# Adaptive-norm block: MLA and forgetting attention, gated merge, PEER expert retrieval

A Trainium2 kernel in raw Bass, and a series of changes to it. Each change is traced through the code, then its result is given.

SP streams the 223 weight blocks of `wstream` through the four slots of `ring`: `w_in[r]` announces a block and `w_used[r]` returns the slot once PE has read it. PE projects, scores and merges eight MLA heads and eight forgetting-attention heads through eight PSUM banks, while ACT and DVE empty those banks and hand them back through counters such as `ada_free`, `proj_free`, `mg_free` and `o_ok`. Pool stores the caches, gathers each head's values into `vh` and loads `aug_q` and `aug_k` for each forgetting head. In the expert phase Pool gathers rows of `peer_u` into `ring` and rows of `peer_v` into `vring` by indirect DMA, DVE reduces the first against `h2_tok`, ACT applies Gelu and builds diagonals, and PE accumulates the second into banks 0 to 3. Semaphore counts, together with drains within an engine, carry this order.

## The inputs

The reference program's inputs, by name, type and shape:

~~~text
x_prompt: float32 [1, 512, 2048]
x_sample: float32 [1, 32, 2048]
c_prompt: float32 [1, 2048]
c_sample: float32 [1, 2048]
cache_mla_latent: float32 [1, 1, 128, 512]
cache_mla_krope: float32 [1, 1, 128, 64]
cache_fox_k: float32 [1, 1, 128, 8, 128]
cache_fox_v: float32 [1, 1, 128, 8, 128]
cache_fox_logf: float32 [1, 1, 128, 8]
w_ada: float32 [1, 2048, 12288]
b_ada: float32 [1, 12288]
norm1_g: float32 [1, 2048]
w_in: float32 [1, 2048, 9288]
fox_fbias: float32 [1, 8]
kv_norm_g: float32 [1, 512]
w_ukv: float32 [1, 512, 2048]
w_o_mla: float32 [1, 1024, 2048]
w_o_fox: float32 [1, 1024, 2048]
w_out: float32 [1, 2048, 2048]
norm2_g: float32 [1, 2048]
peer_wq: float32 [1, 2048, 2048]
peer_keys1: float32 [1, 128, 128]
peer_keys2: float32 [1, 128, 128]
peer_u: float32 [1, 16384, 2048]
peer_v: float32 [1, 16384, 2048]
final_g: float32 [2048]
~~~

## The kernel

This version passes the check below. Parts that the changes do not touch are left out, as marked.

~~~python
import numpy as np
import concourse.bass as bass
from concourse import mybir
from contextlib import ExitStack
D, TP, TS, PAST = 2048, 512, 32, 128
T = TP + TS
P = 128
KC = D // P
NH, HD, ROPE, LORA = 8, 128, 64, 512
NKEY = T + PAST
QT = TP // P
NT = QT + 1
HALF = T // 2
KHALF = NKEY // 2
CHUNK = 64
EPS = 1e-6
NEG = -1e30
SC_MLA = float(HD + ROPE) ** -0.5
SC_FOX = float(HD) ** -0.5
PH, NK, TOPK = 8, 128, 16
SLOTS = PH * TOPK
RING = 4
FB = 8
GR = 4
N_MOD = 6 * KC
ADA_A = 2 * KC
CKV, KRF, FOXV, MLAV = 4, 1, 8, 2
B_CKV = ADA_A
B_KRF = B_CKV + CKV
B_MLAV = B_KRF + KRF
B_MLA = B_MLAV + MLAV
B_FOXV = B_MLA + 4 * NH
B_FOX = B_FOXV + FOXV
B_MERGE = B_FOX + 4 * NH
B_OUT = B_MERGE + 4 * KC
B_WQ = B_OUT + 2 * KC
NB = B_WQ + KC
S_AT = [(2, 0), (3, 0), (2, 128), (4, 0), (3, 256)]
S_W = [128 * (t + 1) for t in range(QT)] + [TS + PAST]
P_AT = [0, 128, 384, 768, 1280]
P_W = P_AT[-1] + S_W[-1]
PT_AT = [0, 512, 896, 1152]
PT_S = 1280
PT_W = PT_S + 2 * TS
def rows(t):
    return P if t < QT else TS
def const_layout():
    names = [("ident", P), ("stack", P), ("band", TP), ("mask_mla", P), ("mask_fox", P), ("iota", TOPK),
             ("cos", T), ("sin", T), ("ones", P), ("zeros", P)]
    at, out = 0, {}
    for n, w in names:
        out[n] = (at, w)
        at += w
    return out, at
def build(nc, wstream, x_t, c_t, b_ada, g1, g2, kvg, final_g, fbias, lat_cache, kr_cache, kf_cache, vf_cache,
          logf_cache, keys, peer_u, peer_v, aug_ones, consts, outs):
    F32, U32 = mybir.dt.float32, mybir.dt.uint32
    ACT, ALU, AX = mybir.ActivationFunctionType, mybir.AluOpType, mybir.AxisListType
    (y_p, y_s, lat_p, kr_p, kf_p, vf_p, lf_p, lat_s, kr_s, kf_s, vf_s, lf_s) = outs
    clay, cw = const_layout()
    aug_q_dram = nc.dram_tensor("aug_q", (NH, 2, T), F32).ap()
    aug_k_dram = nc.dram_tensor("aug_k", (NH, 2, NKEY), F32).ap()
    with ExitStack() as ctx:
        def sb(name, shape, dt=F32):
            return ctx.enter_context(nc.sbuf_tensor(name, shape, dt))
        def sem(name):
            return ctx.enter_context(nc.semaphore(name))
# ... lines 68 to 70 left out
        CW_A = 6 * NH * HD
# ... lines 72 to 80 left out
        def area(name, w, p=P):
            return arena[0:p, offs[name]:offs[name] + w]
# ... lines 83 to 109 left out
        def route(name_w, pat=None, dt=None, **kw):
            w = name_w
            x = ring[:, roff[0] // D, roff[0] % D:roff[0] % D + w]
            roff[0] += w
            if dt is not None:
                x = x.bitcast(dt)
            return x.rearrange(pat, **kw) if pat else x
# ... lines 117 to 152 left out
        NS = TP * SLOTS // P + TS * SLOTS // P
# ... lines 154 to 156 left out
        pb = [ctx.enter_context(nc.psum_tensor(f"pb{i}", [P, 512], F32)) for i in range(8)]
# ... lines 158 to 186 left out
        mg_ps, sig_ok = sem("mg_ps"), sem("sig_ok")
        mg_free = [sem(f"mg_free{b}") for b in range(2)]
        x2_ok = sem("x2_ok")
        q_ok, sc_ps, sc_ok = sem("q_ok"), sem("sc_ps"), sem("sc_ok")
        smx_in, smx_ok, route_ok = sem("smx_in"), sem("smx_ok"), sem("route_ok")
        u_in = [sem(f"u_in{r}") for r in range(GR)]
        u_used = [sem(f"u_used{r}") for r in range(GR)]
        v_in = [sem(f"v_in{r}") for r in range(GR)]
        v_used = [sem(f"v_used{r}") for r in range(GR)]
        dg_ok = [sem(f"dg_ok{r}") for r in range(GR)]
        idx_ok = [sem("idx_u_ok"), sem("idx_v_ok")]
        s_clear = sem("s_clear")
        pool_on = sem("pool_on")
        ht_ps, ht_ok = sem("ht_ps"), sem("ht_ok")
        dot_ok, gelu_ok, wt_ok = sem("dot_ok"), sem("gelu_ok"), sem("wt_ok")
        g2_ps, g2_ok = sem("g2_ps"), sem("g2_ok")
        acc_ok, acc_free, x2t_ps, y_pre, y_ss, y_rs, y_ok, y_out, y_rs2 = (
            sem("acc_ok"), sem("acc_free"), sem("x2t_ps"), sem("y_pre"), sem("y_ss"), sem("y_rs"), sem("y_ok"), sem("y_out"), sem("y_rs2"))
        block = ctx.enter_context(nc.Block())
        UB_MLA = 2
        UB_FOX = UB_MLA + 6 * NH
        UB_OUT = UB_FOX + 4 * NH
        UB_WQ = UB_OUT + 2 * KC
        AD_A = KC // 2
        NSMALL = 11
        @block.sync
        def _(sp):
            with sp.Fori(0, NB // RING) as i:
                for r in range(RING):
                    sp.wait_ge(w_used[r], i)
                    sp.dma_start(ring[:, r, :], wstream[i * RING + r]).then_inc(w_in[r], 16)
            for b in range(NB // RING * RING, NB):
                sp.wait_ge(w_used[b % RING], b // RING)
                sp.dma_start(ring[:, b % RING, :], wstream[b]).then_inc(w_in[b % RING], 16)
        @block.tensor
        def _(pe):
            def mm(out, lhsT, rhs, start=True, stop=True):
                return nc.tensor.matmul(out, lhsT, rhs, start=start, stop=stop)
            def tr(out, in_):
                p = in_.shape[0]
                return nc.tensor.transpose(out, in_, ident[0:p, 0:p])
            def blk(base, j, i=0, per=4):
                b = base + j
                pe.wait_ge(w_in[b % RING], 16 * (b // RING + 1) + 16 * (per // RING) * i)
                return b % RING
            def used(ins, slot):
                ins.then_inc(w_used[slot], 1)
            def ada(base, j, i, region, before, ps):
                s = blk(base, j, i)
                pe.wait_ge(ada_free[region], before + i)
                for k in range(KC):
                    last = mm(ps, ring[:, s, k * P:(k + 1) * P], cT[:, k, :], k == 0, k == KC - 1)
                last.then_inc(ada_ok, 1)
                return s
            def sumsq():
                for hf in range(2):
                    for k in range(KC):
                        last = mm(pb[hf][:, 0:HALF], cn["ones"], hreg[:, k, hf * HALF:(hf + 1) * HALF], k == 0, k == KC - 1)
                    last.then_inc(ssq_ok, 1)
            pe.wait_ge(small_in, 16 * NSMALL)
            pe.wait_ge(sq_ok, 1)
            sumsq()
            pe.wait_ge(silu_ok, 1)
            with pe.Fori(0, ADA_A // 4) as i:
                for j in range(4):
                    s = blk(0, j, i)
                    pe.wait_ge(ada_free[j], i)
                    for k in range(KC):
                        last = mm(pb[2 + j][:, 0:2], ring[:, s, k * P:(k + 1) * P], cT[:, k, :], k == 0, k == KC - 1)
                    last.then_inc(ada_ok, 1)
                    pe.drain().then_inc(w_used[s], 1)
            pe.wait_ge(h_ok, 1)
            def token_major(base, nblk, bank0, tiles, lhs, kper, first):
                for c in range(nblk):
                    s = blk(base, c)
                    for kk in range(kper):
                        k = c * kper + kk
                        for t in tiles:
                            m = rows(t) if t < 5 else P
                            last = mm(pb[bank0 + t][0:m, :], lhs(k, t), ring[:, s, kk * 512:(kk + 1) * 512],
                                      k == 0, k == nblk * kper - 1)
                    used(last, s)
            def h_tile(k, t):
                return hreg[:, k, t * P:t * P + rows(t)]
# ... lines 271 to 282 left out
            last.then_inc(f_ps, 1)
            pe.drain().then_inc(w_used[s], 1)
            for t in range(NT):
                pe.wait_ge(lat_ok, t + 1)
# ... lines 287 to 300 left out
            def lat_tile(k, t):
                a = t * P if t < 5 else T
                return latT[:, k, a:a + (rows(t) if t < 5 else P)]
            for n in range(MLAV):
                if n:
                    pe.wait_ge(tokm_ev, 6)
                token_major(B_MLAV + n, 1, 0, range(6), lat_tile, 4, 0)
                pe.drain().then_inc(tokm, 1)
# ... lines 309 to 312 left out
            last.then_inc(krt_ps, 1)
            pe.wait_ge(tokm_ev, 12)
            pe.wait_ge(krt_ok, 1)
            def project(s, lhs, m, src, width, unit0, i, per, n0=0):
                for hf in range(2):
                    u = unit0 + hf
                    pe.wait_ge(proj_free[hf], u // 2 + (per // 2) * i)
                    for k in range(src.shape[1]):
                        last = mm(pb[hf][0:m, 0:width], lhs(k), src[:, k, hf * width:(hf + 1) * width],
                                  k == 0, k == src.shape[1] - 1)
                    last.then_inc(proj, 1)
                return last
# ... lines 325 to 351 left out
            def weighted_values(g, ada_read):
                pe.wait_ge(prob_ok, g + 1)
                pe.wait_ge(o_ok, g)
                def pt(bank, col, kt):
                    for t in range(kt, QT):
                        last = tr(pb[bank][:, col + (t - kt) * P:col + (t - kt + 1) * P],
                                  prob[:, P_AT[t] + kt * P:P_AT[t] + (kt + 1) * P])
                    return last
# ... lines 360 to 363 left out
                pt(5, 0, 2)
                a = P_AT[QT]
                tr(pb[5][0:TS, 256:256 + TS], prob[0:TS, a:a + TS])
                tr(pb[5][:, 256 + TS:256 + 2 * TS], prob[0:TS, a + TS:a + TS + PAST]).then_inc(pt_ps, 1)
                pe.wait_ge(vh_ok, g + 1)
                pe.wait_ge(pt_ok, 3 * g + 3)
                pe.wait_ge(ada_free[0], ada_read)
                for kt in range(QT):
                    mm(pb[7][:, kt * P:TP], vh[:, kt, :], probT[:, PT_AT[kt]:PT_AT[kt] + TP - kt * P],
                       kt == 0, kt == QT - 1)
                so = pb[5][:, 440:440 + TS]
                mm(so, vh[0:TS, 4, :], probT[0:TS, PT_S:PT_S + TS], True, False)
                mm(so, vh[:, 5, :], probT[:, PT_S + TS:PT_S + 2 * TS], False, True).then_inc(pv_ok, 1)
            def prev(i):
                return 0 if isinstance(i, int) and i == 0 else i - 1
            def ada_pair(base, i, before, o_read):
                pe.wait_ge(o_ok, o_read)
                for j in range(2):
                    s = ada(base, 2 + j, i, 0, before, pb[7][:, 2 * j:2 * j + 2])
                    pe.drain().then_inc(w_used[s], 1)
            def proj_mla(i):
                s = blk(B_MLA, 0, i)
                last = project(s, lambda k: ring[:, s, k * P:(k + 1) * P], P, hreg, HALF, UB_MLA, i, 6)
                pe.drain().then_inc(w_used[s], 1)
                s2 = blk(B_MLA, 1, i)
                project(s2, lambda k: ring[:, s2, k * ROPE:(k + 1) * ROPE], ROPE, hreg, HALF, UB_MLA + 2, i, 6)
                project(s2, lambda k: ring[:, s2, KC * ROPE + k * P:KC * ROPE + (k + 1) * P], P, latT, KHALF, UB_MLA + 4, i, 6)
                pe.drain().then_inc(w_used[s2], 1)
                ada_pair(B_MLA, i, AD_A, prev(i))
            proj_mla(0)
# ... lines 394 to 402 left out
            for n in range(2):
                if n:
                    pe.wait_ge(tokm_ev, 12 + NT)
                token_major(B_FOXV + 4 * n, 4, 0, range(NT), h_tile, 4, 0)
                pe.drain().then_inc(tokm, 1)
            pe.wait_ge(tokm_ev, 12 + 2 * NT)
            pe.wait_ge(kfp_in, 16)
            def proj_fox(i):
                s = blk(B_FOX, 0, i)
                project(s, lambda k: ring[:, s, k * P:(k + 1) * P], P, hreg, HALF, UB_FOX, i, 4)
                pe.drain().then_inc(w_used[s], 1)
                s2 = blk(B_FOX, 1, i)
                project(s2, lambda k: ring[:, s2, k * P:(k + 1) * P], P, hreg, HALF, UB_FOX + 2, i, 4)
                pe.drain().then_inc(w_used[s2], 1)
                ada_pair(B_FOX, i, AD_A + NH, prev(i) + NH)
            def keys_out(h):
                pe.wait_ge(o_ok, NH + h)
                for t in range(NT):
                    m = rows(t)
                    o = pb[5][0:m, t * P:(t + 1) * P] if t < QT else pb[6][0:m, 0:P]
                    last = tr(o, kn[:, t * P:t * P + m])
                last.then_inc(kt_ps, 1)
# ... lines 425 to 427 left out
            keys_out(0)
            with pe.Fori(1, NH) as i:
                proj_fox(i)
                pe.wait_ge(kt_ok, i)
                weighted_values(NH - 1 + i, AD_A + NH + i + 1)
                scores_fox(NH + i, i)
                pe.wait_ge(pt_ok, 3 * NH + 3 * i)
                keys_out(i)
            pe.wait_ge(kt_ok, NH)
            weighted_values(2 * NH - 1, AD_A + 2 * NH)
            pe.wait_ge(exp_ok, 2 * NH)
            pe.wait_ge(o_ok, 2 * NH)
            with pe.Fori(0, KC) as i:
                sm = blk(B_MERGE, 0, i)
                sf = blk(B_MERGE, 1, i)
                so = blk(B_MERGE, 2, i)
                for hf in range(2):
                    cols = slice(hf * HALF, (hf + 1) * HALF)
                    pe.wait_ge(mg_free[hf], i)
                    if hf:
                        s3 = ada(B_MERGE, 3, i, 0, AD_A + 2 * NH, pb[4][:, 0:2])
                        pe.drain().then_inc(w_used[s3], 1)
                    for q, s, off, src, k0, kn_ in [(1, sf, 0, hreg, 0, KC), (2, so, 0, oreg, 0, NH),
                                                    (3, so, NH * P, oreg, NH, NH), (0, sm, 0, hreg, 0, KC)]:
                        if hf and q == 0:
                            pe.wait_ge(ada_free[0], AD_A + 2 * NH + i + 1)
                        for k in range(kn_):
                            last = mm(pb[4 * hf + q][:, 0:HALF], ring[:, s, off + k * P:off + (k + 1) * P],
                                      src[:, k0 + k, cols], k == 0, k == kn_ - 1)
                    last.then_inc(mg_ps, 1)
                pe.drain().then_inc(w_used[sm], 1)
                pe.drain().then_inc(w_used[sf], 1)
                pe.drain().then_inc(w_used[so], 1)
            for b in range(2):
                pe.wait_ge(mg_free[b], KC)
            pe.wait_ge(x_in2, 16)
            with pe.Fori(0, KC // 2) as i:
                for j in range(2):
                    s = blk(B_OUT, j, i)
                    project(s, lambda k: ring[:, s, k * P:(k + 1) * P], P, merged, HALF, UB_OUT + 2 * j, i, 4)
                    pe.drain().then_inc(w_used[s], 1)
                for j in range(2):
                    s3 = ada(B_OUT, 2 + j, i, j, AD_A + (2 * NH + KC if j == 0 else 0), pb[2 + j][:, 0:2])
                    pe.drain().then_inc(w_used[s3], 1)
            pe.wait_ge(sq_ok, 2)
            for b in range(2):
# ... lines 474 to 476 left out
            with pe.Fori(0, KC // 4) as i:
                for j in range(4):
                    s = blk(B_WQ, j, i)
                    project(s, lambda k: ring[:, s, k * P:(k + 1) * P], P, hreg, HALF, UB_WQ + 2 * j, i, 8)
                    pe.drain().then_inc(w_used[s], 1)
                    pe.wait_ge(q_ok, 4 * i + j + 1)
                    pe.wait_ge(sc_ok, 4 * i + j)
                    for t in range(NT):
                        m = rows(t)
                        o = pb[2][0:m, t * P:(t + 1) * P] if t < QT else pb[3][0:m, 0:P]
                        last = mm(o, qn_peer[:, t * P:t * P + m], keyT[:, j % 2, :])
                    last.then_inc(sc_ps, 1)
            def gate2_rows(g):
                for k in range(KC):
                    c = 4 + k // 4
                    last = mm(pb[c][:, (k % 4) * P:(k % 4 + 1) * P],
                              mod[:, 5 * KC + k, g:g + 1].to_broadcast([P, P]), ident)
                last.then_inc(g2_ps, 1)
            def tokens_of(src, t, m, s):
                for k in range(KC):
                    last = tr(pb[4 + k // 4][0:m, (k % 4) * P:(k % 4 + 1) * P], src[:, k, t * P:t * P + m])
                last.then_inc(s, 1)
            def values_begin():
                for c in range(4):
                    mm(pb[c][:, :], cn["zeros"], oreg[:, 0, 0:512], True, False)
            def values_loop(trip0, trips):
                with pe.Fori(trip0, trip0 + trips) as i:
                    for e in range(FB):
                        r, lap = e % GR, e // GR
                        pe.wait_ge(v_in[r], 32 * i + 16 * (lap + 1))
                        pe.wait_ge(dg_ok[r], 2 * i + lap + 1)
                        for c in range(4):
                            last = mm(pb[c][:, :], diag[:, r, :], vring[:, r, c * 512:(c + 1) * 512], False, False)
                        last.then_inc(v_used[r], 1)
            pe.wait_ge(sc_ok, KC)
            gate2_rows(0)
            pe.wait_ge(g2_ok, 1)
            tokens_of(hreg, 0, P, ht_ps)
            for t in range(NT):
                pe.wait_ge(ht_ok, t + 1)
                pe.wait_ge(dot_ok, t + 1)
# ... lines 518 to 521 left out
                values_begin()
                trips = SLOTS // FB if t < QT else TS * SLOTS // P // FB
                values_loop(t * (SLOTS // FB), trips)
                if t + 1 < NT:
                    pe.wait_ge(ht_ok, t + 2)
# ... lines 527 to 535 left out
        def _(act):
            def a(out, in_, fn=ACT.Copy, **kw):
                return nc.scalar.activation(out, in_, fn, **kw)
# ... lines 539 to 569 left out
            def rope_copy(bank, unit, kf, u):
                act.wait_ge(proj, u)
                act.wait_ge(rope_ok, kf)
                a(rope_x, pb[bank][0:ROPE, 0:HALF])
                a(rope_r[0:32, :], pb[bank][32:64, 0:HALF])
                a(rope_r[32:64, :], pb[bank][0:32, 0:HALF])
                return act.drain()
# ... lines 577 to 591 left out
            for n in range(2):
                act.wait_ge(tokm, 2 + n)
                for t in range(6):
                    m = rows(t) if t < 5 else P
                    a(v_tok[0:m, t, n * 512:(n + 1) * 512], pb[t][0:m, :]).then_inc(tokm_ev, 1)
            act.wait_ge(krt_ps, 1)
            a(ktok[:, 0:QT, 0:ROPE], pb[7][:, 0:QT * ROPE].rearrange("p (t d) -> p t d", d=ROPE))
# ... lines 599 to 602 left out
            def softmax_exp(g, scale):
                act.wait_ge(mx_ok, g + 1)
                for t in range(NT):
                    m, (b, c) = rows(t), S_AT[t]
                    a(prob[0:m, P_AT[t]:P_AT[t] + S_W[t]], pb[b][0:m, c:c + S_W[t]], ACT.Exp,
                      bias=stat[0:m, 2, t:t + 1], scale=scale, accum_out=stat[0:m, 3, t:t + 1])
                act.drain().then_inc(exp_ok, 1)
            def copy_pt(g):
                act.wait_ge(pt_ps, 3 * g + 1)
                act.wait_ge(pv_ok, g)
                act.wait_ge(aug_st, 64)
                a(probT[:, 0:512], pb[5][:, :]).then_inc(pt_ok, 1)
                act.wait_ge(pt_ps, 3 * g + 2)
# ... lines 616 to 621 left out
            def copy_o(g):
                act.wait_ge(pv_ok, g + 1)
                a(oreg[:, bass.ds(g, 1), 0:TP], pb[7][:, :].rearrange("p (o t) -> p o t", o=1))
                a(oreg[:, bass.ds(g, 1), TP:T], pb[5][:, 440:440 + TS].rearrange("p (o t) -> p o t", o=1))
                act.drain().then_inc(o_ok, 1)
# ... lines 627 to 648 left out
            for n in range(2):
                act.wait_ge(tokm, 4 + n)
                for t in range(NT):
                    m = rows(t)
                    a(v_tok[0:m, t, n * 512:(n + 1) * 512], pb[t][0:m, :]).then_inc(tokm_ev, 1)
            def evict_fox(i):
                act.wait_ge(s_ok, NH + i)
                act.wait_ge(kt_ps, i)
                for hf in range(2):
                    act.wait_ge(proj, UB_FOX + hf + 1 + 4 * i)
                    a(qn[:, hf * HALF:(hf + 1) * HALF], pb[hf][:, 0:HALF], scale=SC_FOX).then_inc(proj_free[hf], 1)
                for hf in range(2):
                    act.wait_ge(proj, UB_FOX + 2 + hf + 1 + 4 * i)
                    a(kn[:, hf * HALF:(hf + 1) * HALF], pb[hf][:, 0:HALF]).then_inc(proj_free[hf], 1)
            def copy_keys(i):
                act.wait_ge(kt_ps, i + 1)
                act.wait_ge(kt_out, 32 * i)
                act.wait_ge(out_s, 16 * 4)
                a(ktok[:, 0:QT, :], pb[5][:, :].rearrange("p (t d) -> p t d", t=QT))
                a(ktok[0:TS, QT, :], pb[6][0:TS, 0:P])
                act.drain().then_inc(kt_ok, 1)
            evict_fox(0)
            softmax_exp(NH, 1.0)
            copy_keys(0)
            with act.Fori(1, NH) as i:
                evict_fox(i)
                copy_pt(NH - 1 + i)
# ... lines 676 to 680 left out
            act.wait_ge(vh_ok, 2 * NH)
            act.wait_ge(kt_out, 32 * NH)
            act.wait_ge(v_out, 32)
            with act.Fori(0, KC) as i:
                for hf in range(2):
                    act.wait_ge(mg_ps, 2 * i + hf + 1)
                    act.wait_ge(mg_free[hf], i)
                    a(sg[:, 2 * hf, :], pb[4 * hf][:, 0:HALF], ACT.Sigmoid)
                    a(sg[:, 2 * hf + 1, :], pb[4 * hf + 1][:, 0:HALF], ACT.Sigmoid)
                    act.drain().then_inc(sig_ok, 1)
            act.wait_ge(mg_ps, 2 * KC)
            act.dma_start(oreg[:, :, :], x_t).then_inc(x_in2, 16)
            norm(1, 3 * KC)
            act.wait_ge(s_clear, 1)
            with act.Fori(0, KC // 4) as i:
                for j in range(4):
                    n = 4 * i + j
                    act.wait_ge(sc_ps, n)
                    for hf in range(2):
                        act.wait_ge(proj, UB_WQ + 2 * j + hf + 1 + 8 * i)
                        a(qn_peer[:, hf * HALF:(hf + 1) * HALF], pb[hf][:, 0:HALF]).then_inc(proj_free[hf], 1)
                    act.drain().then_inc(q_ok, 1)
                    act.wait_ge(sc_ps, n + 1)
                    a(s_all.rearrange("p t (n k) -> p n t k", k=NK)[:, bass.ds(n, 1), 0:QT, :],
                      pb[2][:, :].rearrange("p (o t k) -> p o t k", o=1, t=QT))
                    a(s_all[0:TS, QT, bass.ds(n * NK, NK)], pb[3][0:TS, 0:P])
                    act.drain().then_inc(sc_ok, 1)
            with act.Fori(0, NT) as t:
                act.wait_ge(smx_in, t + 1)
                a(sc_d, sc_d, ACT.Exp).then_inc(smx_ok, 1)
            act.wait_ge(g2_ps, 1)
            act.wait_ge(route_ok, 1)
            for c in range(4):
                a(g2b[:, c * 512:(c + 1) * 512], pb[4 + c][:, :])
            act.drain().then_inc(g2_ok, 1)
            def copy_h2(t):
                act.wait_ge(ht_ps, t + 1)
                m = rows(t)
                if t:
                    act.wait_ge(dot_ok, t)
                if t < QT:
                    for c in range(4):
                        a(h2_tok[0:m, c * 512:(c + 1) * 512], pb[4 + c][0:m, :])
                else:
                    for g in range(4):
                        for c in range(4):
                            a(h2_tok[32 * g:32 * g + TS, c * 512:(c + 1) * 512], pb[4 + c][0:TS, :])
                act.drain().then_inc(ht_ok, 1)
            def gelu_tile(t):
                act.wait_ge(dot_ok, t + 1)
                c0, w = t * SLOTS, (SLOTS if t < QT else TS)
                a(wts[:, c0:c0 + w], wts[:, c0:c0 + w], ACT.Gelu).then_inc(gelu_ok, 1)
                act.wait_ge(wt_ok, t + 1)
            def diagonals(trip0, trips, base):
                with act.Fori(trip0, trip0 + trips) as i:
                    for e in range(FB):
                        r, lap = e % GR, e // GR
                        act.wait_ge(v_used[r], 2 * i + lap)
                        a(diag[:, r, :], base, scale=wts[:, bass.ds(FB * i + e, 1)]).then_inc(dg_ok[r], 1)
            copy_h2(0)
            for t in range(NT):
                gelu_tile(t)
                if t + 1 < NT:
                    copy_h2(t + 1)
                trips = SLOTS // FB if t < QT else TS * SLOTS // P // FB
                diagonals(t * (SLOTS // FB), trips, ident if t < QT else cn["stack"])
                m = rows(t)
                if t == QT:
# ... lines 749 to 753 left out
                act.wait_ge(y_pre, t + 1)
                a(sq_junk[0:m, :], y_row[0:m, :], ACT.Square, accum_out=stat[0:m, 0, t:t + 1])
                act.drain().then_inc(y_ss, 1)
                act.wait_ge(y_rs, t + 1)
# ... lines 758 to 763 left out
        def _(dve):
            v = nc.vector
            def square(src, n, gate):
                v.tensor_tensor(hreg[:, :, :], src[:, :, :], src[:, :, :], ALU.mult)
                dve.drain().then_inc(sq_ok, 1)
            def ada_out(a0, region, idx, ps):
                dve.wait_ge(ada_ok, a0)
                v.tensor_scalar(mod[:, bass.ds(idx, 1), :].rearrange("p o g -> p (o g)"), ps,
                                bad[:, bass.ds(idx, 1)], None, ALU.add).then_inc(ada_free[region], 1)
            def ada_pair_out(a0, idx):
                dve.wait_ge(ada_ok, a0)
                for j in range(2):
                    last = v.tensor_scalar(mod[:, bass.ds(idx + j, 1), :].rearrange("p o g -> p (o g)"), pb[7][:, 2 * j:2 * j + 2],
                                           bad[:, bass.ds(idx + j, 1)], None, ALU.add)
                last.then_inc(ada_free[0], 1)
            def norm(n, src, g, scale0):
                for hf in range(2):
                    dve.wait_ge(ssq_ok, 2 * n + hf + 1)
                    v.tensor_scalar(rstd[:, hf * HALF:(hf + 1) * HALF], pb[hf][:, 0:HALF], 1.0 / D, EPS, ALU.mult, ALU.add)
                dve.drain()
                v.reciprocal(rstd[:, :], rstd[:, :])
                dve.drain().then_inc(var_ok, 1)
            def norm2(n, src, g, scale0):
                dve.wait_ge(rstd_ok, n + 1)
                v.tensor_scalar(cf[:, :, :], mod[:, scale0:scale0 + KC, :], 1.0, None, ALU.add)
                dve.drain()
                v.tensor_tensor(cf[:, :, :], cf[:, :, :], g[:, :].rearrange("p (k o) -> p k o", o=1).to_broadcast([P, KC, 2]), ALU.mult)
                dve.drain().then_inc(cf_ok, 1)
                with dve.Fori(0, KC) as k:
                    v.tensor_tensor(hreg[:, bass.ds(k, 1), :].rearrange("p o t -> p (o t)"),
                                    src[:, bass.ds(k, 1), :].rearrange("p o t -> p (o t)"), rstd[:, :], ALU.mult).then_inc(hn_ok, 1)
            v.memset(stat[:, :, :], 1.0)
            v.memset(logf[:, 0:5, :], 0.0)
# ... lines 797 to 811 left out
            def rotate(dst, hf, n):
                dve.wait_ge(rope_in, n)
                cols = slice(hf * HALF, (hf + 1) * HALF)
                v.tensor_tensor(rope_x, rope_x, cn["cos"][0:ROPE, cols], ALU.mult)
                v.tensor_tensor(rope_r, rope_r, cn["sin"][0:ROPE, cols], ALU.mult)
                dve.drain()
                v.tensor_tensor(dst[:, cols], rope_x, rope_r, ALU.add)
                dve.drain().then_inc(rope_ok, 1)
# ... lines 820 to 832 left out
            for t in range(NT):
                m = rows(t)
                v.scalar_tensor_tensor(lat_tok[0:m, t, :], pb[t][0:m, :], stat[0:m, 1, t:t + 1], kvgb[0:m, :],
                                       ALU.mult, ALU.mult).then_inc(lat_ok, 1)
            dve.wait_ge(f_l, 1)
            v.tensor_tensor(fw[:, 5, :], fw[:, 4, :], fw[:, 3, :], ALU.subtract)
# ... lines 839 to 866 left out
            def divide(g):
                dve.wait_ge(exp_ok, g + 1)
                v.reciprocal(stat[:, 3, :], stat[:, 3, :])
                dve.drain()
                for t in range(NT):
                    m = rows(t)
                    pr = prob[0:m, P_AT[t]:P_AT[t] + S_W[t]]
                    v.tensor_scalar(pr, pr, stat[0:m, 3, t:t + 1], None, ALU.mult)
                dve.drain().then_inc(prob_ok, 1)
# ... lines 876 to 887 left out
            with dve.Fori(0, KC) as i:
                for hf in range(2):
# ... lines 890 to 896 left out
                    v.tensor_tensor(merged[:, bass.ds(i, 1), hf * HALF:(hf + 1) * HALF].rearrange("p o t -> p (o t)"), s0, s1, ALU.add)
                    dve.drain().then_inc(mg_free[hf], 1)
            dve.wait_ge(x_in2, 16)
            with dve.Fori(0, KC // 2) as i:
                for j in range(2):
                    for hf in range(2):
                        dve.wait_ge(proj, UB_OUT + 2 * j + hf + 1 + 4 * i)
                        parts = [(0, HALF, 0)] if hf == 0 else [(HALF, TP, 0), (TP, T, 1)]
                        for a_, b_, g in parts:
                            xr = oreg[:, bass.ds(2 * i + j, 1), a_:b_].rearrange("p o t -> p (o t)")
                            v.scalar_tensor_tensor(xr, pb[hf][:, a_ - hf * HALF:b_ - hf * HALF],
                                                   mod[:, bass.ds(2 * KC + 2 * i + j, 1), g:g + 1].rearrange("p o g -> p (o g)"),
                                                   xr, ALU.mult, ALU.add)
                        dve.drain().then_inc(proj_free[hf], 1)
                for j in range(2):
                    ada_out(ADA_A + 4 * NH + KC + 2 * i + j + 1, j, 5 * KC + 2 * i + j, pb[2 + j][:, 0:2])
            dve.drain()
            square(oreg, 1, None)
            norm(1, oreg, g2T, 4 * KC)
            norm2(1, oreg, g2T, 4 * KC)
            dve.wait_ge(proj_free[1], UB_WQ // 2)
            v.memset(s_all[:, QT, :], 0.0)
            dve.drain().then_inc(s_clear, 1)
            dve.wait_ge(sc_ok, KC)
            with dve.Fori(0, NT) as t:
                v.tensor_copy(wk[:, 0:D], s_all[:, bass.ds(t, 1), :].rearrange("p o n -> p (o n)"))
                dve.drain()
                def top16(src, rep, val, ind):
                    n = len(src)
                    for q in range(n):
# ... lines 927 to 979 left out
                v.tensor_tensor(gate_all[:, bass.ds(t, 1), :].rearrange("p o (h k) -> p (o h) k", h=PH), sc_d,
                                sc_s[:, :].rearrange("p (h o) -> p h o", o=1).to_broadcast([P, PH, TOPK]), ALU.mult)
                v.tensor_copy(exp_all[:, bass.ds(t, 1), :].rearrange("p o (h k) -> p (o h) k", h=PH), ex_f)
                dve.drain()
            v.tensor_copy(experts[:, 0:QT * SLOTS], exp_all[:, 0:QT, :].rearrange("p t s -> p (t s)"))
            v.tensor_copy(gates[:, 0:QT * SLOTS], gate_all[:, 0:QT, :].rearrange("p t s -> p (t s)"))
            for g in range(4):
                v.tensor_copy(experts[32 * g:32 * g + 32, QT * SLOTS:NS], exp_all[0:TS, QT, 32 * g:32 * g + 32])
                v.tensor_copy(gates[32 * g:32 * g + 32, QT * SLOTS:NS], gate_all[0:TS, QT, 32 * g:32 * g + 32])
            dve.drain().then_inc(route_ok, 1)
            def dot_products(t):
                dve.wait_ge(ht_ok, t + 1)
                trips = SLOTS // FB if t < QT else TS * SLOTS // P // FB
                t0 = t * (SLOTS // FB)
                with dve.Fori(t0, t0 + trips) as i:
                    for e in range(FB):
                        r, lap = e % GR, e // GR
                        dve.wait_ge(u_in[r], 32 * i + 16 * (lap + 1))
                        v.tensor_tensor_reduce(out=dot_junk, in0=ring[:, r, :], in1=h2_tok[:, :], scale=1.0, scalar=0.0,
                                               op0=ALU.mult, op1=ALU.add, accum_out=dots[:, e:e + 1])
                        dve.drain().then_inc(u_used[r], 1)
                    dve.drain()
                    v.tensor_copy(wts[:, bass.ds(FB * i, FB)], dots[:, :])
                    dve.drain()
                dve.drain().then_inc(dot_ok, 1)
            def weights(t):
                dve.wait_ge(gelu_ok, t + 1)
                c0, w = t * SLOTS, (SLOTS if t < QT else TS)
                v.tensor_tensor(wts[:, c0:c0 + w], wts[:, c0:c0 + w], gates[:, c0:c0 + w], ALU.mult)
                dve.drain().then_inc(wt_ok, 1)
            def finish(t):
                m = rows(t)
                dve.wait_ge(acc_ok, t + 1)
                dve.wait_ge(x2t_ps, t + 1)
                if t:
                    dve.wait_ge(y_out, 16 * t)
                if t == QT:
                    dve.wait_ge(g2_ok, 2)
                for c in range(4):
                    v.tensor_tensor(y_row[0:m, c * 512:(c + 1) * 512], pb[c][0:m, :], g2b[0:m, c * 512:(c + 1) * 512], ALU.mult)
                dve.drain()
                for c in range(4):
                    v.tensor_tensor(y_row[0:m, c * 512:(c + 1) * 512], y_row[0:m, c * 512:(c + 1) * 512], pb[4 + c][0:m, :], ALU.add)
                dve.drain().then_inc(acc_free, 1)
                dve.drain().then_inc(y_pre, 1)
                dve.wait_ge(y_ss, t + 1)
                st = stat[0:m, 1, t:t + 1]
                v.tensor_scalar(st, stat[0:m, 0, t:t + 1], 1.0 / D, EPS, ALU.mult, ALU.add)
                dve.drain()
                v.reciprocal(st, st)
                dve.drain().then_inc(y_rs, 1)
                dve.wait_ge(y_rs2, t + 1)
                v.scalar_tensor_tensor(y_row[0:m, :], y_row[0:m, :], st, fgb[0:m, :], ALU.mult, ALU.mult).then_inc(y_ok, 1)
            dot_products(0)
            weights(0)
            for t in range(NT):
                if t + 1 < NT:
                    dot_products(t + 1)
                finish(t)
                if t + 1 < NT:
                    weights(t + 1)
        @block.gpsimd
        def _(pool):
            g = nc.gpsimd
            pool.wait_ge(lat_ok, NT)
            pool.dma_start(lat_p[0, 0].rearrange("(t p) c -> p t c", p=P), lat_tok[:, 0:QT, :]).then_inc(lat_out, 16)
            pool.dma_start(lat_s[0, 0], lat_tok[0:TS, QT, :]).then_inc(lat_out, 16)
            pool.wait_ge(logf_ok, 1)
            pool.dma_start(lf_p[0, 0].rearrange("(t p) h -> p t h", p=P), logf[:, 0:QT, :]).then_inc(out_s, 16)
            pool.dma_start(lf_s[0, 0], logf[0:TS, QT, :]).then_inc(out_s, 16)
            pool.wait_ge(frow_ok, 1)
            pool.dma_start(aug_q_dram[:, 0, :], frow[:, 0, 0:T]).then_inc(aug_st, 16)
            pool.dma_start(aug_k_dram[:, 1, :], frow[:, 1, :]).then_inc(aug_st, 16)
            pool.dma_start(aug_q_dram[:, 1, :], aug_ones[:, 0:T]).then_inc(aug_st, 16)
            pool.dma_start(aug_k_dram[:, 0, :], aug_ones).then_inc(aug_st, 16)
            pool.wait_ge(krt_ok, 1)
            pool.dma_start(kr_p[0, 0].rearrange("(t p) d -> p t d", p=P), ktok[:, 0:QT, 0:ROPE]).then_inc(out_s, 16)
            pool.dma_start(kr_s[0, 0], ktok[0:TS, QT, 0:ROPE]).then_inc(out_s, 16)
            def head_values(gh, h):
                pool.wait_ge(pv_ok, gh)
                for t in range(6):
                    m = rows(t) if t < 5 else P
                    g.tensor_copy(vh[0:m, t, :], v_tok[0:m, t, bass.ds(h * HD, HD)])
                pool.drain().then_inc(vh_ok, 1)
            pool.wait_ge(tokm_ev, 12)
            with pool.Fori(0, NH) as i:
                head_values(i, i)
            pool.wait_ge(s_ok, NH)
            pool.dma_start(kf_past, kf_cache).then_inc(kfp_in, 16)
            pool.dma_start(v_tok[:, 5, :], vf_cache).then_inc(vfp_in, 16)
            pool.wait_ge(tokm_ev, 12 + 2 * NT)
            pool.dma_start(vf_p[0, 0].rearrange("(t p) h d -> p t (h d)", p=P), v_tok[:, 0:QT, :]).then_inc(v_out, 16)
            pool.dma_start(vf_s[0, 0].rearrange("s h d -> s (h d)"), v_tok[0:TS, QT, :]).then_inc(v_out, 16)
            pool.wait_ge(vfp_in, 16)
            pool.wait_ge(aug_st, 64)
            kfp_o = kf_p[0, 0].rearrange("(t p) h d -> p t h d", p=P)
            with pool.Fori(0, NH) as i:
                pool.wait_ge(s_ok, NH + i)
                pool.sem_inc(pool_on, 1)
                pool.dma_start(aug_q, aug_q_dram[bass.ds(i, 1)].rearrange("o r t -> (o r) t")).then_inc(aug_in, 16)
                pool.dma_start(aug_k, aug_k_dram[bass.ds(i, 1)].rearrange("o r t -> (o r) t")).then_inc(aug_in, 16)
                head_values(NH + i, i)
                pool.wait_ge(kt_ok, i + 1)
                pool.sem_inc(pool_on, 1)
                pool.dma_start(kfp_o[:, :, bass.ds(i, 1), :].rearrange("p t o d -> p t (o d)"), ktok[:, 0:QT, :]).then_inc(kt_out, 16)
                pool.dma_start(kf_s[0, 0, :, bass.ds(i, 1), :].rearrange("s o d -> s (o d)"), ktok[0:TS, QT, :]).then_inc(kt_out, 16)
            pool.wait_ge(route_ok, 1)
            pool.wait_ge(s_clear, 1)
            for r in range(RING):
                pool.wait_ge(w_used[r], (NB - r + RING - 1) // RING)
            def rows_of(table, dst, s_in, s_used, i, which):
                for lap in range(FB // GR):
                    idx = idx8[:, 2 * which + lap, :]
                    g.tensor_copy(idx, experts[:, bass.ds(FB * i + GR * lap, GR)]).then_inc(idx_ok[which], 1)
                    pool.wait_ge(idx_ok[which], 2 * i + lap + 1)
                    for r in range(GR):
                        pool.wait_ge(s_used[r], 2 * i + lap)
                        pool.sem_inc(pool_on, 1)
                        g.indirect_dma_start(out=dst[:, r, :], out_offset=None, in_=table,
                                             in_offset=bass.IndirectOffsetOnAxis(ap=idx[:, r:r + 1], axis=0)).then_inc(s_in[r], 16)
            LAG = SLOTS // FB
            TRIPS = NS // FB
            with pool.Fori(0, LAG) as i:
                rows_of(peer_u, ring, u_in, u_used, i, 0)
            with pool.Fori(LAG, TRIPS) as i:
                rows_of(peer_u, ring, u_in, u_used, i, 0)
                rows_of(peer_v, vring, v_in, v_used, i - LAG, 1)
            with pool.Fori(TRIPS - LAG, TRIPS) as i:
                rows_of(peer_v, vring, v_in, v_used, i, 1)
            pool.wait_ge(out_s, 64)
            pool.wait_ge(v_out, 32)
            pool.wait_ge(kt_out, 32 * NH)
            pool.wait_ge(lat_out, 32)
def kernel(**inp):
# ... lines 1114 to 1116 left out
    def feat(a):
        return np.ascontiguousarray(a.T.reshape(-1, P, a.shape[0]).transpose(1, 0, 2))
    def cols(v):
        return np.ascontiguousarray(v.reshape(-1, P).T)
    def block(w):
        return w.reshape(-1, P, w.shape[1]).transpose(1, 0, 2).reshape(P, -1)
    def pad(*parts):
        b = np.zeros((P, D), np.float32)
        at = 0
        for p_ in parts:
            b[:, at:at + p_.shape[1]] = p_
            at += p_.shape[1]
        return b
# ... lines 1130 to 1137 left out
    def ada(n):
        return block(w_ada[:, n * P:(n + 1) * P])
    stream = np.empty((NB, P, D), np.float32)
    n = [0]
    def put(b):
        stream[n[0]] = b
        n[0] += 1
# ... lines 1145 to 1182 left out
    def const(name, a):
        cst[:a.shape[0], lay[name][0]:lay[name][0] + a.shape[1]] = a
# ... lines 1185 to 1223 left out
    args = {k: nc.dram_tensor(k, a.shape, f32, kind="ExternalInput").ap() for k, a in arrays.items()}
    outs = [nc.dram_tensor(f"out{j}", s, f32, kind="ExternalOutput").ap() for j, s in enumerate(shapes)]
# ... lines 1226 to 1229 left out
~~~

## The check

Each version is built for the chip and then run in the instruction-level simulator with its race detector on. The run must end, and the outputs must be finite and agree with the reference within bounds. A version can fail by a data race (a PSUM bank conflict among them), a semaphore race, a deadlock, NaN or inf, wrong values, a read of memory that it has not written, or a refusal by the build. The simulator fills memory that was never written with NaN and refuses most reads of bytes that still belong to an earlier tile.

## Change 1, to the kernel above

~~~diff
--- before.py
+++ after.py
@@ -213,10 +213,10 @@
         def _(sp):
             with sp.Fori(0, NB // RING) as i:
                 for r in range(RING):
-                    sp.wait_ge(w_used[r], i)
+                    sp.wait_ge(w_used[r], i + 1)
                     sp.dma_start(ring[:, r, :], wstream[i * RING + r]).then_inc(w_in[r], 16)
             for b in range(NB // RING * RING, NB):
-                sp.wait_ge(w_used[b % RING], b // RING)
+                sp.wait_ge(w_used[b % RING], b // RING + 1)
                 sp.dma_start(ring[:, b % RING, :], wstream[b]).then_inc(w_in[b % RING], 16)
         @block.tensor
         def _(pe):
@@ -233,7 +233,7 @@
                 ins.then_inc(w_used[slot], 1)
             def ada(base, j, i, region, before, ps):
                 s = blk(base, j, i)
-                pe.wait_ge(ada_free[region], before + i)
+                pe.wait_ge(ada_free[region], before + i + 1)
                 for k in range(KC):
                     last = mm(ps, ring[:, s, k * P:(k + 1) * P], cT[:, k, :], k == 0, k == KC - 1)
                 last.then_inc(ada_ok, 1)
@@ -450,7 +450,7 @@
                     for q, s, off, src, k0, kn_ in [(1, sf, 0, hreg, 0, KC), (2, so, 0, oreg, 0, NH),
                                                     (3, so, NH * P, oreg, NH, NH), (0, sm, 0, hreg, 0, KC)]:
                         if hf and q == 0:
-                            pe.wait_ge(ada_free[0], AD_A + 2 * NH + i + 1)
+                            pe.wait_ge(ada_free[0], AD_A + 2 * NH + i + 2)
                         for k in range(kn_):
                             last = mm(pb[4 * hf + q][:, 0:HALF], ring[:, s, off + k * P:off + (k + 1) * P],
                                       src[:, k0 + k, cols], k == 0, k == kn_ - 1)
@@ -459,7 +459,7 @@
                 pe.drain().then_inc(w_used[sf], 1)
                 pe.drain().then_inc(w_used[so], 1)
             for b in range(2):
-                pe.wait_ge(mg_free[b], KC)
+                pe.wait_ge(mg_free[b], KC + 1)
             pe.wait_ge(x_in2, 16)
             with pe.Fori(0, KC // 2) as i:
                 for j in range(2):
@@ -480,7 +480,7 @@
                     project(s, lambda k: ring[:, s, k * P:(k + 1) * P], P, hreg, HALF, UB_WQ + 2 * j, i, 8)
                     pe.drain().then_inc(w_used[s], 1)
                     pe.wait_ge(q_ok, 4 * i + j + 1)
-                    pe.wait_ge(sc_ok, 4 * i + j)
+                    pe.wait_ge(sc_ok, 4 * i + j + 1)
                     for t in range(NT):
                         m = rows(t)
                         o = pb[2][0:m, t * P:(t + 1) * P] if t < QT else pb[3][0:m, 0:P]
@@ -508,7 +508,7 @@
                         for c in range(4):
                             last = mm(pb[c][:, :], diag[:, r, :], vring[:, r, c * 512:(c + 1) * 512], False, False)
                         last.then_inc(v_used[r], 1)
-            pe.wait_ge(sc_ok, KC)
+            pe.wait_ge(sc_ok, KC + 1)
             gate2_rows(0)
             pe.wait_ge(g2_ok, 1)
             tokens_of(hreg, 0, P, ht_ps)
@@ -684,7 +684,7 @@
             with act.Fori(0, KC) as i:
                 for hf in range(2):
                     act.wait_ge(mg_ps, 2 * i + hf + 1)
-                    act.wait_ge(mg_free[hf], i)
+                    act.wait_ge(mg_free[hf], i + 1)
                     a(sg[:, 2 * hf, :], pb[4 * hf][:, 0:HALF], ACT.Sigmoid)
                     a(sg[:, 2 * hf + 1, :], pb[4 * hf + 1][:, 0:HALF], ACT.Sigmoid)
                     act.drain().then_inc(sig_ok, 1)
@@ -695,7 +695,6 @@
             with act.Fori(0, KC // 4) as i:
                 for j in range(4):
                     n = 4 * i + j
-                    act.wait_ge(sc_ps, n)
                     for hf in range(2):
                         act.wait_ge(proj, UB_WQ + 2 * j + hf + 1 + 8 * i)
                         a(qn_peer[:, hf * HALF:(hf + 1) * HALF], pb[hf][:, 0:HALF]).then_inc(proj_free[hf], 1)
@@ -735,7 +734,7 @@
                 with act.Fori(trip0, trip0 + trips) as i:
                     for e in range(FB):
                         r, lap = e % GR, e // GR
-                        act.wait_ge(v_used[r], 2 * i + lap)
+                        act.wait_ge(v_used[r], 2 * i + lap + 1)
                         a(diag[:, r, :], base, scale=wts[:, bass.ds(FB * i + e, 1)]).then_inc(dg_ok[r], 1)
             copy_h2(0)
             for t in range(NT):
@@ -917,7 +916,7 @@
             dve.wait_ge(proj_free[1], UB_WQ // 2)
             v.memset(s_all[:, QT, :], 0.0)
             dve.drain().then_inc(s_clear, 1)
-            dve.wait_ge(sc_ok, KC)
+            dve.wait_ge(sc_ok, KC + 1)
             with dve.Fori(0, NT) as t:
                 v.tensor_copy(wk[:, 0:D], s_all[:, bass.ds(t, 1), :].rearrange("p o n -> p (o n)"))
                 dve.drain()
@@ -1041,6 +1040,8 @@
         @block.gpsimd
         def _(pool):
             g = nc.gpsimd
+            for s in w_used + ada_free + mg_free + u_used + v_used + [sc_ok]:
+                pool.sem_inc(s, 1)
             pool.wait_ge(lat_ok, NT)
             pool.dma_start(lat_p[0, 0].rearrange("(t p) c -> p t c", p=P), lat_tok[:, 0:QT, :]).then_inc(lat_out, 16)
             pool.dma_start(lat_s[0, 0], lat_tok[0:TS, QT, :]).then_inc(lat_out, 16)
@@ -1062,7 +1063,8 @@
                     g.tensor_copy(vh[0:m, t, :], v_tok[0:m, t, bass.ds(h * HD, HD)])
                 pool.drain().then_inc(vh_ok, 1)
             pool.wait_ge(tokm_ev, 12)
-            with pool.Fori(0, NH) as i:
+            head_values(0, 0)
+            with pool.Fori(1, NH) as i:
                 head_values(i, i)
             pool.wait_ge(s_ok, NH)
             pool.dma_start(kf_past, kf_cache).then_inc(kfp_in, 16)
@@ -1086,14 +1088,14 @@
             pool.wait_ge(route_ok, 1)
             pool.wait_ge(s_clear, 1)
             for r in range(RING):
-                pool.wait_ge(w_used[r], (NB - r + RING - 1) // RING)
+                pool.wait_ge(w_used[r], (NB - r + RING - 1) // RING + 1)
             def rows_of(table, dst, s_in, s_used, i, which):
                 for lap in range(FB // GR):
                     idx = idx8[:, 2 * which + lap, :]
                     g.tensor_copy(idx, experts[:, bass.ds(FB * i + GR * lap, GR)]).then_inc(idx_ok[which], 1)
                     pool.wait_ge(idx_ok[which], 2 * i + lap + 1)
                     for r in range(GR):
-                        pool.wait_ge(s_used[r], 2 * i + lap)
+                        pool.wait_ge(s_used[r], 2 * i + lap + 1)
                         pool.sem_inc(pool_on, 1)
                         g.indirect_dma_start(out=dst[:, r, :], out_offset=None, in_=table,
                                              in_offset=bass.IndirectOffsetOnAxis(ap=idx[:, r:r + 1], axis=0)).then_inc(s_in[r], 16)
~~~

The Pool engine pre-increments six groups of semaphores, a set of waits on them is raised by one, `act.wait_ge(sc_ps, n)` is dropped, and `head_values(0, 0)` is peeled. Two things are to be checked: whether every PE wait on `ada_free` and `mg_free` admits a bank write only after the bank's last result is read, and whether `qn_peer` is rewritten only after its score matmuls finish.

`ada` now asks for `before + i + 1` and the merge loop for `AD_A + 2 * NH + i + 2`, which allows for Pool's extra one. PE's first loop, `with pe.Fori(0, ADA_A // 4) as i`, does not call `ada` and keeps `pe.wait_ge(ada_free[j], i)`. Behind it sixteen matmuls write `pb[2 + j][:, 0:2]`, the first with start set. On DVE, `ada_out` reads its bank and adds one to `ada_free[region]`. Pool's add takes `ada_free[0]` to 1 before any read, and DVE's first takes it to 2. Trip 1 with `j` at 0 asks for 1, so Pool's add alone releases PE to overwrite columns that DVE may not have read.

`pe.wait_ge(ada_free[0], ada_read)` and `pe.wait_ge(mg_free[hf], i)` are one short as well, but lie later in PE's program.

For `qn_peer`, ACT's iteration n - 1 already passed `act.wait_ge(sc_ps, n + 1)` with its own n, which is the dropped threshold. Matmuls complete in order, so that place holds. The `ada_free[0]` wait can be met by either of two engines, which is a semaphore race.

Verdict: it fails with a semaphore race.

Result: the version failed with a semaphore race.

~~~text
SemaphoreRace: PE (I-147) waits for semaphore $121 ada_free0 >= 1, which can be met by Pool (I-4725) (incremented it to 1) and also by DVE (I-3675) (incremented it to 2): on hardware the wait may pass after either.
~~~

## Change 2, to the kernel above

~~~diff
--- before.py
+++ after.py
@@ -194,9 +194,8 @@
         v_in = [sem(f"v_in{r}") for r in range(GR)]
         v_used = [sem(f"v_used{r}") for r in range(GR)]
         dg_ok = [sem(f"dg_ok{r}") for r in range(GR)]
-        idx_ok = [sem("idx_u_ok"), sem("idx_v_ok")]
+        idx_u, idx_v = sem("idx_u"), sem("idx_v")
         s_clear = sem("s_clear")
-        pool_on = sem("pool_on")
         ht_ps, ht_ok = sem("ht_ps"), sem("ht_ok")
         dot_ok, gelu_ok, wt_ok = sem("dot_ok"), sem("gelu_ok"), sem("wt_ok")
         g2_ps, g2_ok = sem("g2_ps"), sem("g2_ok")
@@ -1041,6 +1040,7 @@
         @block.gpsimd
         def _(pool):
             g = nc.gpsimd
+            idle = pool.alloc_register("idle")
             pool.wait_ge(lat_ok, NT)
             pool.dma_start(lat_p[0, 0].rearrange("(t p) c -> p t c", p=P), lat_tok[:, 0:QT, :]).then_inc(lat_out, 16)
             pool.dma_start(lat_s[0, 0], lat_tok[0:TS, QT, :]).then_inc(lat_out, 16)
@@ -1075,12 +1075,12 @@
             kfp_o = kf_p[0, 0].rearrange("(t p) h d -> p t h d", p=P)
             with pool.Fori(0, NH) as i:
                 pool.wait_ge(s_ok, NH + i)
-                pool.sem_inc(pool_on, 1)
+                pool.reg_mov(idle, 0)
                 pool.dma_start(aug_q, aug_q_dram[bass.ds(i, 1)].rearrange("o r t -> (o r) t")).then_inc(aug_in, 16)
                 pool.dma_start(aug_k, aug_k_dram[bass.ds(i, 1)].rearrange("o r t -> (o r) t")).then_inc(aug_in, 16)
                 head_values(NH + i, i)
                 pool.wait_ge(kt_ok, i + 1)
-                pool.sem_inc(pool_on, 1)
+                pool.wait_ge(tokm_ev, 12 + 2 * NT)
                 pool.dma_start(kfp_o[:, :, bass.ds(i, 1), :].rearrange("p t o d -> p t (o d)"), ktok[:, 0:QT, :]).then_inc(kt_out, 16)
                 pool.dma_start(kf_s[0, 0, :, bass.ds(i, 1), :].rearrange("s o d -> s (o d)"), ktok[0:TS, QT, :]).then_inc(kt_out, 16)
             pool.wait_ge(route_ok, 1)
@@ -1090,11 +1090,11 @@
             def rows_of(table, dst, s_in, s_used, i, which):
                 for lap in range(FB // GR):
                     idx = idx8[:, 2 * which + lap, :]
-                    g.tensor_copy(idx, experts[:, bass.ds(FB * i + GR * lap, GR)]).then_inc(idx_ok[which], 1)
-                    pool.wait_ge(idx_ok[which], 2 * i + lap + 1)
+                    g.tensor_copy(idx, experts[:, bass.ds(FB * i + GR * lap, GR)])
+                    pool.drain()
                     for r in range(GR):
                         pool.wait_ge(s_used[r], 2 * i + lap)
-                        pool.sem_inc(pool_on, 1)
+                        pool.wait_ge(route_ok, 1)
                         g.indirect_dma_start(out=dst[:, r, :], out_offset=None, in_=table,
                                              in_offset=bass.IndirectOffsetOnAxis(ap=idx[:, r:r + 1], axis=0)).then_inc(s_in[r], 16)
             LAG = SLOTS // FB
~~~

The `idx_ok` handshake in `rows_of` becomes `pool.drain()`, and each `pool_on` increment ahead of a DMA becomes a `reg_mov` or a further wait. Two things are to be checked: whether the copy into `idx8` has landed before `indirect_dma_start` reads it, and whether every DMA that followed a `pool_on` increment is still held by the `s_ok`, `kt_ok` or `s_used` wait ahead of it.

`g.tensor_copy(idx, experts[...])` runs on Pool's eight cores, and `pool.drain()` now stands between it and the four indirect DMAs that take offsets from `idx[:, r:r + 1]`. The Trainium skill's page "PSUM — Partial Sum Buffer" says a drain waits for the engine to go fully idle, so all cores have written `idx8` before Pool issues the first gather. Reuse is covered too: trip `i + 1` rewrites lap 0's columns only after lap 1 of trip `i` saw every `s_used[r]` at 2i + 1, which means lap 0's four gathers landed and were consumed.

The three `pool_on` increments each followed a wait that is still printed ahead of the DMA: `s_ok` at `NH + i` before `aug_q`, `kt_ok` at `i + 1` before `kfp_o`, and `s_used[r]` at `2 * i + lap` before each gather. A `reg_mov` writes only a register. The added waits ask for `tokm_ev` at 22 and `route_ok` at 1, both already passed earlier on Pool, and counts do not fall. No DMA loses its order and no wait can stick.

Verdict: it passes the check.

Result: the version passed the check.

## Change 3, on top of change 2

~~~diff
--- before.py
+++ after.py
@@ -995,13 +995,11 @@
                         r, lap = e % GR, e // GR
                         dve.wait_ge(u_in[r], 32 * i + 16 * (lap + 1))
                         v.tensor_tensor_reduce(out=dot_junk, in0=ring[:, r, :], in1=h2_tok[:, :], scale=1.0, scalar=0.0,
-                                               op0=ALU.mult, op1=ALU.add, accum_out=dots[:, e:e + 1])
-                        dve.drain().then_inc(u_used[r], 1)
+                                               op0=ALU.mult, op1=ALU.add, accum_out=dots[:, e:e + 1]).then_inc(u_used[r], 1)
                     dve.drain()
                     v.tensor_copy(wts[:, bass.ds(FB * i, FB)], dots[:, :])
                     dve.drain()
                 dve.drain().then_inc(dot_ok, 1)
-            def weights(t):
                 dve.wait_ge(gelu_ok, t + 1)
                 c0, w = t * SLOTS, (SLOTS if t < QT else TS)
                 v.tensor_tensor(wts[:, c0:c0 + w], wts[:, c0:c0 + w], gates[:, c0:c0 + w], ALU.mult)
@@ -1030,17 +1028,13 @@
                 dve.wait_ge(y_rs2, t + 1)
                 v.scalar_tensor_tensor(y_row[0:m, :], y_row[0:m, :], st, fgb[0:m, :], ALU.mult, ALU.mult).then_inc(y_ok, 1)
             dot_products(0)
-            weights(0)
             for t in range(NT):
                 if t + 1 < NT:
                     dot_products(t + 1)
                 finish(t)
-                if t + 1 < NT:
-                    weights(t + 1)
         @block.gpsimd
         def _(pool):
             g = nc.gpsimd
-            idle = pool.alloc_register("idle")
             pool.wait_ge(lat_ok, NT)
             pool.dma_start(lat_p[0, 0].rearrange("(t p) c -> p t c", p=P), lat_tok[:, 0:QT, :]).then_inc(lat_out, 16)
             pool.dma_start(lat_s[0, 0], lat_tok[0:TS, QT, :]).then_inc(lat_out, 16)
@@ -1075,7 +1069,7 @@
             kfp_o = kf_p[0, 0].rearrange("(t p) h d -> p t h d", p=P)
             with pool.Fori(0, NH) as i:
                 pool.wait_ge(s_ok, NH + i)
-                pool.reg_mov(idle, 0)
+                pool.wait_ge(aug_st, 64)
                 pool.dma_start(aug_q, aug_q_dram[bass.ds(i, 1)].rearrange("o r t -> (o r) t")).then_inc(aug_in, 16)
                 pool.dma_start(aug_k, aug_k_dram[bass.ds(i, 1)].rearrange("o r t -> (o r) t")).then_inc(aug_in, 16)
                 head_values(NH + i, i)
~~~

`weights` is folded into `dot_products`, `u_used` is signalled by `tensor_tensor_reduce` itself without a drain, and a wait on `aug_st` replaces the `reg_mov`. Two things are to be checked: whether consecutive reductions may write `dot_junk` and release `ring` slots without the drain, and whether the `gelu_ok` wait in `dot_products(t + 1)` can be met before `finish(t)` runs.

In `dot_products(0)` every `v.tensor_tensor_reduce` writes the same `out=dot_junk`, while `accum_out=dots[:, e:e + 1]` moves by a column. An increment attached to an engine instruction fires on its completion, so `u_used[r]` still frees a `ring` slot only after its read. Between `e` at 0 and `e` at 1, however, DVE has only `dve.wait_ge(u_in[r], ...)`, which waits for a DMA. The Trainium skill's page "VectorE: DVE Perf Modes" says the flush between two Vector operations is not a data-visibility fence. The second write of `dot_junk` is unordered against the first. `wts` is copied from `dots`, so on a chip this order alone would change no product.

The second place is a deadlock. `dot_products(1)` asks `gelu_ok` for 2 before DVE reaches `finish(0)`. ACT made it 1 in `gelu_tile(0)` and must pass `act.wait_ge(y_pre, t + 1)`, here 1, before `gelu_tile(1)`; `y_pre` is raised in `finish(0)`. That circle would stop a chip, but it closes a whole tile later. The unordered `dot_junk` writes come in the first trip, as a data race.

Verdict: it fails with a data race.

Result: the version failed with a data race.

~~~text
RaceCondition: Single-core race (core 0)
WRITE(arena) without proper synchronization with prior op WRITE(arena) which is DVE instruction #1337, but this WRITE is only synchronized with DVE instructions through #1336.
Prior Instruction I-4364 : DVE TENSOR_TENSOR_REDUCE wait:S[u_in0]>=R[DVE_tmp_4361] out=[dt.bfloat16@arena_set+20480:[[32768, 128], [1, 2048]], dt.float32@dots_set:[[8, 128], [1, 1]]] in=[dt.float32@ring_set:[[8192, 128], [1, 2048]], dt.float32@arena_set+12288:[[16384, 128], [1, 2048]], 0, 1] isa_opcode=174 verify=True op_name=TENSOR_TENSOR_REDUCE rd1_en=True subdim=0 shape=CustomDveShape.TTSS imm2=0.0 row=1 perf_max=0 stateful=False 
[cut]
~~~
